# A change to a kernel

A Trainium2 kernel in raw Bass. Each change is traced through the code before it is run; then its result is given, and at the end why.

## The inputs

From the reference program:

~~~python
D_MODEL = 1024
BATCH = 1
SEQ = 1024
DEPTH = 2
DEC_BATCH = 8
DEC_SEQ = 1
PAST_LEN = 1024
PAGE_SIZE = 128
HEAD_DIM = 64
N_A_HEADS = 8
A_WIDTH = N_A_HEADS * HEAD_DIM
N_Q_HEADS = 8
N_KV_HEADS = 2
GQA_GROUP = N_Q_HEADS // N_KV_HEADS
B_WIDTH = N_Q_HEADS * HEAD_DIM
KV_WIDTH = N_KV_HEADS * HEAD_DIM
MIX_WIDTH = A_WIDTH + B_WIDTH
DECAY_LORA = 64
AAA_LORA = 64
GATE_LORA = 160
A_PROJ = 3 * A_WIDTH + DECAY_LORA + AAA_LORA + GATE_LORA
B_PROJ = B_WIDTH + 2 * KV_WIDTH
IN_PROJ = A_PROJ + B_PROJ
WINDOW = 128
BLOCK = WINDOW
WIN_BUF = min(WINDOW, PAST_LEN)
D_FF = -(-8 * D_MODEL // (3 * 256)) * 256
ROPE_THETA = 10000.0
NORM_EPS = 1e-5
LNX_EPS = 64e-5
ATTN_SCALE = HEAD_DIM ** -0.5
kernel_name = "hybrid_rwkv7_swa_sink_decoder_step"
F32 = jnp.float32
~~~

The reference program's inputs, by name, type and shape:

~~~text
x_prompt: float32 [1, 1024, 1024]
x_sample: float32 [8, 1, 1024]
state_rwkv: float32 [2, 8, 8, 64, 64]
state_shift: float32 [2, 8, 1824]
cache_k_win: float32 [2, 8, 128, 2, 64]
cache_v_win: float32 [2, 8, 128, 2, 64]
attn_norm: float32 [2, 1024]
w_in: float32 [2, 1024, 2592]
mu: float32 [2, 1824]
w0: float32 [2, 512]
w_decay_up: float32 [2, 64, 512]
a0: float32 [2, 512]
w_a_up: float32 [2, 64, 512]
w_g_up: float32 [2, 160, 512]
k_k: float32 [2, 512]
k_a: float32 [2, 512]
r_k: float32 [2, 8, 64]
lnx_g: float32 [2, 512]
lnx_b: float32 [2, 512]
sinks: float32 [2, 8]
w_out: float32 [2, 1024, 1024]
ffn_norm: float32 [2, 1024]
w_gate: float32 [2, 1024, 2816]
w_up: float32 [2, 1024, 2816]
w_down: float32 [2, 2816, 1024]
final_norm: float32 [1024]
~~~

## The kernel

This version passes the check below. Parts that the changes do not touch are left out, as marked.

~~~python
from contextlib import ExitStack
import numpy as np
import concourse.bass as bass
from concourse import mybir
F32 = mybir.dt.float32
F32R = mybir.dt.float32r
ALU = mybir.AluOpType
ACT = mybir.ActivationFunctionType
AX = mybir.AxisListType
L = 2
DM = 1024
KT = DM // 128
NP_, NS = 1024, 8
T = NP_ + NS
NC3, CW = 3, T // 3
HD = 64
NPAIR = 4
CH = 64
NCH = NP_ // CH
FF = 2816
NFF = FF // 128
NIN = 21
# ... lines 23 to 35 left out
SCALE = HD ** -0.5
EPS, LNX_EPS = 1e-5, 64e-5
ENGINES = ("tensor", "vector", "scalar", "pool")
# ... lines 39 to 56 left out
        self.at, self.per_round = {}, {}
# ... lines 58 to 74 left out
    def step(self, name=None, ahead=0):
        self.load(self.own, name, ahead)
        return 1
    def also(self, name):
        self.steps.at[self.l, name] = self.total(self.own)
    def mine(self):
        return self.total(self.own)
    def at(self, name, back=0):
        return self.steps.known[0][self.l - back, name] if self.steps.known else 1
# ... lines 84 to 88 left out
    def step(self, name=None):
        self.n += 1
        self.steps.at[self.own, self.n] = None
        self.steps.per_round[self.own] = max(self.n, self.steps.per_round.get(self.own, 0))
        if name is not None:
            self.steps.at[self.own, name] = self.n
        return 1
def chunk_at(steps, own, name, l, c, n=NCH):
    if steps.known is None:
        return 1
    at, per_round = steps.known
    off = name if isinstance(name, int) else at[own, name]
    return l * (n * per_round[own]) + (c * per_round[own] + (CHUNK_CREDIT + off))
def bcast(v, axis, n):
    v = v.unsqueeze(axis)
    shape = list(v.shape)
    shape[axis] = n
    return v.to_broadcast(shape)
# ... lines 107 to 119 left out
HH, HL, PJ = 0, KT * T, 2 * KT * T
EX = PJ + NIN * T
TOTAL = (END - BASE) // 4
RING = TOTAL - 9 * U
FIXED = RING - NCST - 160
def program(nc, d, steps):
    with ExitStack() as ctx:
        fence = ctx.enter_context(nc.sbuf_tensor("fence", [128, (nc.sbuf_bytes_remaining - 64) // 4], F32))
        del fence
        at = lambda name, n, off, dt=F32: nc.alloc_sbuf_tensor_at(name, [128, n], dt, offset=BASE + 4 * off)
# ... lines 130 to 139 left out
        bank = [ctx.enter_context(nc.psum_tensor(f"bank{i}", [128, 512], F32)) for i in range(8)]
# ... lines 141 to 144 left out
        eps_rms, eps_lnx = dpar[:, 16:17], dpar[:, 17:18]
        sp = Space(nc, "f_", (PJ + KT * T, EX))
# ... lines 147 to 150 left out
        sp = Space(nc, "n_", (PJ + KT * T + 6 * T + KT * CW, EX))
# ... lines 152 to 155 left out
        sp = Space(nc, "s_", (EX, FIXED))
# ... lines 157 to 166 left out
        amask, stat = at("a_mask", 256, EX + 2440), at("a_stats", 128, EX + 2696)
        ks = at("a_k_swapped", T, EX + 2824)
        att_tmp = at("a_high_tmp", T, EX + 2824, F32R)
        sel = at("a_select", 512, EX + 3856)
        Kw, Vw, VwT, smd = (at(f"a_{n}", 1024, PJ + 1024 * i)[:, :].rearrange("p (b t) -> p b t", b=8)
                            for i, n in enumerate(("k_window", "v_window", "v_window_t", "scores_dec")))
        qz, pTd, ov = (at(f"a_{n}", 64, EX + 2440 + 64 * i) for i, n in enumerate(("q_dec", "probs_dec_t", "o_dec")))
# ... lines 174 to 186 left out
        bb = at("b_heads", 4 * T, EX)[:, :].rearrange("p (k t) -> p k t", k=4)
# ... lines 188 to 192 left out
        lw_t = at("w_log_decay", 4 * NCH * 65, QT)
        lw = lw_t[:, :].rearrange("p (k n t) -> p k n t", k=4, n=NCH)
# ... lines 195 to 200 left out
        NX = at("c_NX", 4096, EX)[:, :].rearrange("p (f b s) -> p f b s", f=2, b=32)
        pend = at("c_P_end", 64, EX + 4128)[:, :].rearrange("p (k n) -> p k n", k=4)
        hk = at("e_heads_kk", 32, EX + 4192)[:, :].rearrange("p (k h) -> p k h", k=4)
        hr = at("e_heads_r_k", 32, EX + 4256)[:, :].rearrange("p (k h) -> p k h", k=4)
        kdec = at("d_k_heads", 32, EX + 4288)[:, :].rearrange("p (k t) -> p k t", k=4)
        wg = at("e_w_gate_up", 1024, RING + 2048)[:, :].rearrange("p (w n) -> p w n", w=2)
        bdec = at("d_b_heads", 32, EX + 4224)[:, :].rearrange("p (k t) -> p k t", k=4)
        ksq = [at(f"e_k_squared{q}", T, QT + 5 * T - T * q) for q in range(2)]
        e2_t = at("e_exp_up", 4 * NCH * 65, RING)
        e2 = e2_t[:, :].rearrange("p (k n t) -> p k n t", k=4, n=NCH)
        e2_flat = e2_t[:, :].rearrange("p (k m) -> p k m", k=4)
        wda = at("e_w_decay_a", 512, RING + 7168)
        smask = at("e_scan_mask", NCH * 65, RING + 8176)
# ... lines 214 to 224 left out
        k_rows, b_rows = (lo, hi), (hi, lo)
        heads_of = lambda v: v.rearrange("p (g i) -> p g i", g=8)
        yt = [at(f"y_tokens{m}", 512, (PJ + 12 * T + 512 * m, RING + 4608, RING + 6144)[max(m - 2, 0)]) for m in range(5)]
        bv = [at(f"y_bonus_v{m}", 512, (PJ + 12 * T + 1536 + 512 * m, RING + 5120, RING + 5632)[max(m - 2, 0)]) for m in range(5)]
        lgr = at("y_ln_gain", 512, RING + 7168)
# ... lines 230 to 236 stand in the diff
        t1, t2, t3 = ((ta[n], tb[n]) for n in range(3))
        wdec = at("d_decay", 32, FIXED + NCST + 128)[:, :].rearrange("p (k t) -> p k t", k=4)
        rdec = at("d_r_heads", 32, EX + 4192)[:, :].rearrange("p (k t) -> p k t", k=4)
        dy, dyc, dsq, drs, dbp, dbo = (at(f"d_{n}", 32, EX + 3584 + 32 * i) for i, n in enumerate(("y", "centred", "squares", "root", "r_k_k", "bonus")))
        by4 = lambda v: v[:, 0:32].rearrange("p (k t) -> p k t", k=4)
# ... lines 242 to 247 stand in the diff
        TOKENS = (slice(0, 128), slice(128, 256), slice(CW - 128, CW))
        BY_TOKEN = slice(CW, CW + 3)
        out_order = lambda k, c: 2 * k + c if c < 2 else 2 * KT + TURN.index(k)
        out_at = lambda i: divmod(i, 2) if i < 2 * KT else (TURN[i - 2 * KT], 2)
        sem = lambda n: ctx.enter_context(nc.semaphore(n))
        tensor_steps, vector_steps, scalar_steps, pool_steps = (sem(n + "_steps") for n in ENGINES)
        x_in = [sem(f"x_in{c}") for c in range(NC3)]
        const_in, par_in, shift_in, rope_in, keys_in, mask_in, select_in, window_in, lora_in, smask_in, state_in, wg_in, lg_in = (sem(n) for n in (
            "const_in", "par_in", "shift_in", "rope_in", "keys_in", "mask_in", "select_in", "window_in", "lora_in", "smask_in", "state_in", "wg_in", "lg_in"))
# ... lines 257 to 281 left out
        def _(eng):
# ... lines 283 to 302 left out
            for l in e.layers(L):
# ... lines 304 to 333 left out
                for k in range(4):
                    eng.wait_ge(scalar_steps, e.at(f"att_high{k}"))
                    eng.dma_start(kept_tile("att_high_keep", k), att_tmp[:, :].bitcast(F32)).then_inc(att_high_out, e.load("att_high_out", f"att_high_out{k}"))
                    eng.wait_ge(pool_steps, e.at(f"att_low{k}"))
# ... lines 338 to 348 left out
                eng.dma_start(lgr[:, :], row("lgr")).then_inc(lg_in, e.load("lg_in", "lg_in"))
# ... lines 350 to 354 left out
                eng.wait_ge(tensor_steps, e.at(f"y{NCH - 2}"))
                eng.sem_inc(sync_idle, 1)
                fill_dma(l, NIN, wait=False)
                eng.wait_ge(tensor_steps, e.at(f"y{NCH - 1}"))
                fill_dma(l, NIN + 1, wait=False)
                eng.wait_ge(vector_steps, e.at(f"S_new{NCH - 1}"))
# ... lines 361 to 364 left out
                eng.wait_ge(pool_steps, e.at("out_low13"))
                eng.dma_start(x[:, 4:8, 0:2 * CW], kept[:, 4:8, 0:2 * CW]).then_inc(x_back[4], e.load("x_back4", "x_back4"))
                for k in range(NIN + 3, UL + 3 if l < L - 1 else UL):
# ... lines 368 to 370 left out
                    if k == NIN + 9:
                        eng.wait_ge(pool_steps, e.at("out_low23"))
# ... lines 373 to 397 left out
        def _(eng):
            e = Count(steps, "pool")
            eng.sem_inc(pool_steps, CREDIT)
# ... lines 401 to 406 left out
            for l in e.layers(L):
                def att_low(k):
                    eng.wait_ge(scalar_steps, e.at(f"att_high{k}"))
                    v = proj[:, 15 + k, :]
                    eng.tensor_tensor(v.bitcast(F32R), v, att_tmp[:, :].bitcast(F32), ALU.subtract).then_inc(pool_steps, e.step(f"att_low{k}"))
                def k_squared(o):
# ... lines 413 to 417 left out
                    eng.tensor_tensor(ksq[o % 2][:, :], proj[:, 4 + o, :], proj[:, 4 + o, :], ALU.mult).then_inc(pool_steps, e.step(f"ksq{o}"))
# ... lines 419 to 433 left out
                eng.memset(lw[:, :, :, 0], 0.0).then_inc(pool_steps, e.step("lw_zero"))
# ... lines 435 to 437 left out
                for f in range(2):
                    eng.memset(inv[f][:, :], 0.0).then_inc(pool_steps, e.step())
                eng.wait_ge(pool_steps, e.mine())
                for f in range(2):
                    eng.memset(inv[f][:, 0:1024:33], 1.0).then_inc(pool_steps, e.step(f"unit{f}"))
                eng.wait_ge(shift_out, e.at("shift_out"))
                eng.wait_ge(scalar_steps, e.at("exp_down0"))
                eng.tensor_copy(pend, lw[:, :, :, 64]).then_inc(pool_steps, e.step("p_end"))
                eng.wait_ge(vector_steps, e.at("r_down3"))
                eng.memset(St[0], 0.0).then_inc(pool_steps, e.step("S_zero"))
                for h in range(2):
                    eng.wait_ge(pool_steps, e.mine())
                    eng.memset(Tt[64 * h + 32:64 * h + 64, :, :, :, 0:32], 0.0).then_inc(pool_steps, e.step("T12_zero" if h else None))
                eng.wait_ge(pool_steps, e.mine())
                def out_low(c, o):
                    eng.wait_ge(scalar_steps, e.at(f"out_high{c}{o}"))
# ... lines 454 to 465 stand in the diff
                    out_low(1, o)
                eng.wait_ge(vector_steps, e.at("y_n7"))
                fill_low(l, NIN + 1)
                eng.wait_ge(tensor_steps, e.at("yt7"))
                fill_low(l, NIN + 2)
                for k in range(NIN + 3, UL + 3 if l < L - 1 else UL):
                    fill_low(l, k)
                    if k == NIN + 7:
                        for o in range(4):
                            out_low(2, o)
            for c in range(NC3):
                for k in range(1, KT):
                    eng.wait_ge(scalar_steps, e.at(f"nf_sq{c}{k}"))
                    if k > 1:
                        eng.wait_ge(pool_steps, e.mine())
                    eng.tensor_tensor(acc[:, c, :], acc[:, c, :] if k > 1 else sq[:, 0, :], sq[:, k, :], ALU.add).then_inc(pool_steps, e.step(f"nf_sum{c}{k}"))
        @block.scalar
        def _(eng):
# ... lines 484 to 497 left out
            def root(p, c):
                eng.wait_ge(tensor_steps, e.at(f"{p}_ss{c}"))
                a(std[:, c, :], bank[6 + c % 2][:, 0:CW], ACT.Sqrt, bias=eps_rms, scale=1.0 / DM).then_inc(scalar_steps, e.step(f"{p}_std{c}"))
            def token_root(c):
                eng.wait_ge(tensor_steps, e.at(f"nf_ss{c}"))
                a(std[:, c, 0:3], bank[c][:, BY_TOKEN], ACT.Sqrt, bias=eps_rms, scale=1.0 / DM).then_inc(scalar_steps, e.step(f"nf_std{c}"))
            eng.wait_ge(vector_steps, e.at("eps"))
            for l in e.layers(L):
                def high(c):
# ... lines 507 to 510 left out
                    for k in range(KT):
# ... lines 512 to 515 left out
                        a(hh[:, k, cs(c)], x[:, k, cs(c)], ACT.Copy, scale=pc("an", k)).then_inc(scalar_steps, e.step(f"n1_high{c}{k}"))
# ... lines 517 to 538 left out
                def att_exp(i):
                    k0 = 0 if i > 1 else WIN
                    eng.wait_ge(vector_steps, e.at(f"a_negmax{i}"))
                    for j in range(4):
                        v = sm[i % 4][:, j, k0:256]
                        a(v, v, ACT.Exp, bias=st(i, 1, j), accum_out=st(i, 3, j)).then_inc(scalar_steps, e.step())
                    a(st(i, 4, 0, 4), st(i, 2, 0, 4), ACT.Exp).then_inc(scalar_steps, e.step(f"a_exp{i}"))
                def att_scale(i):
                    k0 = 0 if i > 1 else WIN
                    eng.wait_ge(vector_steps, e.at(f"a_recip{i}"))
                    for j in range(1, 4):
                        v = sm[i % 4][:, j, k0:256]
                        a(v, v, ACT.Copy, scale=st(i, 5, j)).then_inc(scalar_steps, e.step(f"a_scaled_high{i}" if j == 3 else None))
# ... lines 552 to 563 left out
                def att_slot(s):
# ... lines 565 to 577 left out
                    if s == DEC_VT:
                        eng.wait_ge(vector_steps, e.at("d_sub"))
                        a(smd[0:8, :, :], smd[0:8, :, :], ACT.Exp).then_inc(scalar_steps, e.step("d_exp"))
                        a(stat[0:8, 8:16], stat[0:8, 0:8], ACT.Exp, bias=par[0:8, PAR["sinkcol"]:PAR["sinkcol"] + 1],
                          scale=-1.0).then_inc(scalar_steps, e.step("d_sinkexp"))
# ... lines 583 to 594 left out
                    if s in HIGH_AT:
                        k = HIGH_AT[s]
                        if k:
                            eng.wait_ge(att_high_out, e.at(f"att_high_out{k - 1}"))
                            eng.wait_ge(pool_steps, e.at(f"att_low{k - 1}"))
# ... lines 600 to 602 left out
                    if s == KK_ROOT:
                        eng.wait_ge(tensor_steps, e.at(f"kk_sum{NC3 - 1}"))
                        for c in range(NC3):
                            a(nrm[0:8, cs(c)], bank[c][0:8, 0:CW], ACT.Sqrt).then_inc(scalar_steps, e.step(f"knorm{c}"))
# ... lines 607 to 625 left out
                eng.wait_ge(pool_steps, e.at("lw_zero"))
# ... lines 627 to 629 left out
                def lora(i):
# ... lines 631 to 634 left out
                    for q in range(2):
                        eng.wait_ge(tensor_steps, e.at(f"lora_part{o}{q}"))
                        a(lw[:, o, 8 * q:8 * q + 8, 1:65], bank[q][:, :].rearrange("p (n t) -> p n t", n=8),
                                 ACT.Sigmoid, bias=pc("w0", o)).then_inc(scalar_steps, e.step(f"lw{o}{q}"))
                        a(bb[:, o, 512 * q:512 * q + 512], bank[3 + q][:, :], ACT.Sigmoid, bias=pc("a0", o)).then_inc(scalar_steps, e.step(f"a{o}{q}"))
                    eng.wait_ge(tensor_steps, e.at(f"lora{o}"))
                    a(lwd[:, o, :], bank[2][:, 0:8], ACT.Sigmoid, bias=pc("w0", o)).then_inc(scalar_steps, e.step())
                    a(bb[:, o, NP_:T], bank[2][:, 8:16], ACT.Sigmoid, bias=pc("a0", o)).then_inc(scalar_steps, e.step(f"lora_ev{o}"))
# ... lines 643 to 645 left out
                    a(at_[i % 2][:, :], bb[:, o, :], ACT.Identity, bias=omka[:, o:o + 1], scale=pc("k_a", o)).then_inc(scalar_steps, e.step(f"a_term{o}"))
# ... lines 647 to 650 left out
                for o in PAIRS:
                    eng.wait_ge(vector_steps, e.at(f"log_sum{o}"))
                    a(e2_flat[:, o, :], lw_flat[:, o, :], ACT.Exp, scale=CDEC).then_inc(scalar_steps, e.step(f"exp_up{o}"))
                    eng.wait_ge(scalar_steps, e.mine())
                    a(lw_flat[:, o, :], lw_flat[:, o, :], ACT.Exp, scale=-CDEC).then_inc(scalar_steps, e.step(f"exp_down{o}"))
                a(wdec, lwd, ACT.Exp, scale=-CDEC).then_inc(scalar_steps, e.step("wdec"))
                eng.wait_ge(vector_steps, e.at("b_dec"))
                for f in range(2):
                    for o in range(4) if f else PAIRS:
                        eng.wait_ge(tensor_steps, e.at(f"X{f}{o}"))
# ... lines 661 to 676 left out
                def keys(n):
# ... lines 678 to 680 left out
                    eng.copy(BKT, bank[2][:, :].rearrange("p (k t) -> p k t", k=4)).then_inc(scalar_steps, e.step(f"bk_ev{n}"))
# ... lines 682 to 689 left out
                                 ).then_inc(scalar_steps, e.step(f"t21_ev{n}_{h}"))
                def y_square(m):
                    eng.wait_ge(vector_steps, e.at(f"y_centred{m}"))
                    if m:
                        eng.wait_ge(vector_steps, e.at(f"y_ss{m - 1}"))
# ... lines 695 to 704 stand in the diff
                for w in range(2):
                    for h in range(2):
                        corner(0, h, w)
                for h in range(2):
                    corner(1, h, 0)
                for n in range(NCH):
# ... lines 711 to 716 left out
                    if n - 1 in SQUARE_AT:
                        y_root(SQUARE_AT[n - 1])
# ... lines 719 to 723 left out
                    if n + 1 < NCH:
# ... lines 725 to 729 left out
                    if n - 1 in (12, 13):
                        eng.wait_ge(vector_steps, e.at("y_gated2"))
                        out_high(0, 2 * n - 26)
                        out_high(0, 2 * n - 25)
                    if n == NCH - 1:
# ... lines 735 to 741 stand in the diff
                                 ).then_inc(scalar_steps, e.step(f"y_ev{n}" if h else None))
                    if n + 2 < NCH:
                        corner(n + 2, 0, 0)
                        corner(n + 2, 1, 0)
                eng.wait_ge(vector_steps, e.at("y_gated5"))
# ... lines 747 to 752 left out
                y_root(7)
# ... lines 754 to 762 left out
                for k in range(KT):
# ... lines 764 to 767 left out
                    if k == 5:
                        eng.wait_ge(tensor_steps, e.at("dn_var"))
                        a(drs[:, 0:32], bank[2][:, 64:96], ACT.Sqrt, bias=eps_lnx, scale=1.0 / HD).then_inc(scalar_steps, e.step("dn_root"))
# ... lines 771 to 773 left out
                def high2(c, k):
                    if k == 0:
                        eng.wait_ge(vector_steps, e.at(f"wo_add{TURN[-1] if c == 2 else KT - 1}{c}"))
                    a(hh[:, k, cs(c)], x[:, k, cs(c)], ACT.Copy, scale=pc("fn", k)).then_inc(scalar_steps, e.step(f"n2_high{c}{k}"))
# ... lines 778 to 828 left out
            for c in range(NC3):
                for k in range(KT):
                    eng.wait_ge(vector_steps, e.at(f"ff{NR - 1}_add{c}{k}", back=1))
                    if c:
                        eng.wait_ge(pool_steps, e.at(f"nf_sum{c - 1}{max(k, 1)}"))
# ... lines 834 to 838 left out
        def _(eng):
# ... lines 840 to 842 left out
            def inverse(p, c):
                eng.wait_ge(scalar_steps, e.at(f"{p}_std{c}"))
                eng.reciprocal(rstd[:, c, :], std[:, c, :]).then_inc(vector_steps, e.step(f"{p}_recip{c}"))
# ... lines 846 to 849 left out
            def token_inverse(l, c):
                eng.wait_ge(scalar_steps, e.at(f"nf_std{c}", back=e.l - l))
                eng.reciprocal(rstd[:, c, 0:3], std[:, c, 0:3]).then_inc(vector_steps, e.step(f"nf_recip{c}", ahead=l - e.l))
# ... lines 853 to 858 left out
            eng.memset(eps_lnx, LNX_EPS).then_inc(vector_steps, e.step("eps"))
            for l in e.layers(L):
                eng.wait_ge(par_in, 16 * (l + 1))
                ts(negkk, par[:, PAR["k_k"]:PAR["k_k"] + 4], -1.0, None, ALU.mult).then_inc(vector_steps, e.step())
                ts(omka, par[:, PAR["k_a"]:PAR["k_a"] + 4], -1.0, 1.0, ALU.mult, ALU.add).then_inc(vector_steps, e.step())
# ... lines 864 to 871 left out
                def sums(c):
                    for k in range(1, KT):
# ... lines 874 to 876 left out
                        tt(acc[:, c, :], acc[:, c, :] if k > 1 else sq[:, 0, :], sq[:, k, :], ALU.add).then_inc(vector_steps, e.step(f"n1_sum{c}" if k == KT - 1 else None))
# ... lines 878 to 889 left out
                def shifted(u):
                    k = ORDER[u]
                    eng.wait_ge(vector_steps, e.at(f"shift_dif{k}"))
                    stt(proj[:, k, 1:NP_], dif[:, 0:NP_ - 1], par[:, PAR["mu"] + k:PAR["mu"] + k + 1], proj[:, k, 1:NP_],
                        ALU.mult, ALU.add).then_inc(vector_steps, e.step(f"shifted{k}"))
                def edges(first, last, name):
# ... lines 896 to 903 left out
                    tt(edge[:, w], edge[:, w], bcast(mu, 2, 8), ALU.mult).then_inc(vector_steps, e.step())
                    eng.wait_ge(vector_steps, e.mine())
                    tt(proj[:, w, NP_:T], raw9[:, w, 1:9], edge[:, w], ALU.add).then_inc(vector_steps, e.step(name))
                def rope(p, c):
# ... lines 908 to 916 left out
                    tt(qt, qt, rt[:, :], ALU.add).then_inc(vector_steps, e.step(f"rq_add{p}{c}"))
                st = lambda i, w, n=4: stat[:, 32 * (i % 4) + 4 * w:32 * (i % 4) + 4 * w + n]
                sink_of = lambda i: par[:, PAR["sink"] + 4 * (i % 2):PAR["sink"] + 4 * (i % 2) + 4]
                def att_denominator(i):
                    k0 = 0 if i > 1 else WIN
                    eng.wait_ge(scalar_steps, e.at(f"a_exp{i}"))
                    tt(st(i, 3), st(i, 3), st(i, 4), ALU.add).then_inc(vector_steps, e.step())
                    eng.wait_ge(vector_steps, e.mine())
                    eng.reciprocal(st(i, 5), st(i, 3)).then_inc(vector_steps, e.step(f"a_recip{i}"))
# ... lines 926 to 928 left out
                def att_scores(i):
# ... lines 930 to 935 left out
                    for h in range(2):
                        stt(sm[i % 4][:, h:h + 3:2, k0:256], bank[h][:, :].rearrange("p (j t) -> p j t", j=2)[:, :, k0:256], SCALE,
                            bcast(amask[:, k0:256], 1, 2), ALU.mult, ALU.add).then_inc(vector_steps, e.step(f"a_sc{i}" if h else None))
                    eng.wait_ge(vector_steps, e.mine())
                    eng.tensor_reduce(st(i, 0), sm[i % 4][:, :, k0:256], AX.X, ALU.max).then_inc(vector_steps, e.step())
# ... lines 941 to 953 left out
                bcol = lambda v: bcast(v, 2, 128)
                def dec_scores():
# ... lines 956 to 960 left out
                    eng.tensor_reduce(dm, smd[0:8], AX.X, ALU.max).then_inc(vector_steps, e.step())
# ... lines 962 to 965 left out
                def dec_probs():
                    eng.wait_ge(scalar_steps, e.at("d_exp"))
                    eng.tensor_reduce(dd, smd[0:8], AX.X, ALU.add).then_inc(vector_steps, e.step())
                    eng.wait_ge(scalar_steps, e.at("d_sinkexp"))
                    eng.wait_ge(vector_steps, e.mine())
                    tt(dd, dd, stat[0:8, 8:16], ALU.add).then_inc(vector_steps, e.step())
                    eng.wait_ge(vector_steps, e.mine())
                    eng.reciprocal(dr, dd).then_inc(vector_steps, e.step())
# ... lines 974 to 977 left out
                def heads_kk():
                    eng.wait_ge(tensor_steps, e.at("d_place"))
                    tt(hk, heads, bcast(kkv, 2, 8), ALU.mult).then_inc(vector_steps, e.step())
                    eng.wait_ge(vector_steps, e.mine())
                    tt(hk, hk, bcast(kkv, 2, 8), ALU.mult).then_inc(vector_steps, e.step("heads_kk"))
                    tt(hr, heads, bcast(par[:, PAR["r_k"]:PAR["r_k"] + 4], 2, 8), ALU.mult).then_inc(vector_steps, e.step("heads_r_k"))
                def kk_recip(c):
# ... lines 985 to 987 left out
                    eng.reciprocal(nrm[0:8, cs(c)], nrm[0:8, cs(c)]).then_inc(vector_steps, e.step(f"kk_recip{c}"))
# ... lines 989 to 1032 left out
                def log_sum(o):
                    eng.wait_ge(scalar_steps, e.at(f"lw{o}1"))
                    eng.wait_ge(pool_steps, e.at("lw_zero"))
                    eng.wait_ge(smask_in, e.at("smask_in"))
                    eng.tensor_tensor_scan(lw_flat[:, o, :], smask[:, :], lw_flat[:, o, :], 0.0, ALU.mult, ALU.add).then_inc(vector_steps, e.step(f"log_sum{o}"))
# ... lines 1038 to 1074 left out
                def eliminate(f, first, last):
                    N, W = elim[f], inv[f][:, :].rearrange("p (t s) -> p t s", t=32)
                    for j in range(first, last):
# ... lines 1078 to 1080 left out
                        tt(pr, bcast(N[:, 32 * j + j + 1:32 * j + 32], 2, done), bcast(W[:, j, 0:done], 1, left), ALU.mult).then_inc(vector_steps, e.step())
                        eng.wait_ge(vector_steps, e.mine())
                        tt(W[:, j + 1:32, 0:done], W[:, j + 1:32, 0:done], pr, ALU.add).then_inc(vector_steps, e.step(f"gone{f}_{j}"))
# ... lines 1084 to 1094 left out
                eng.wait_ge(pool_steps, e.at("unit1"))
                eliminate(0, 0, 31)
                eng.wait_ge(vector_steps, e.mine())
                eng.wait_ge(pool_steps, e.at("p_end"))
                blocks_out(0, every, 1, "T_out01")
                def grams(n):
                    for h in range(2):
# ... lines 1102 to 1104 left out
                        tt(GM[n % 2][:, h], bank[h][:, :].rearrange("p (k t) -> p k t", k=4), bcast(c_("gram"), 1, 4), ALU.mult
                           ).then_inc(vector_steps, e.step(f"gram{n}" if h else None))
                def y_centre(m):
                    v = heads_of(yt[m % 5][:, :])
                    eng.wait_ge(scalar_steps, e.at(f"y_ev{2 * m + 1}"))
                    if m:
                        eng.wait_ge(vector_steps, e.at(f"y_centred{m - 1}"))
                    eng.tensor_reduce(ymu[:, :], v, AX.X, ALU.add).then_inc(vector_steps, e.step(f"y_mu{m}"))
                    eng.wait_ge(vector_steps, e.at(f"y_mu{m}"))
# ... lines 1114 to 1133 stand in the diff
                    tt(z[:, :], z[:, :], bv[m % 5][:, :], ALU.add).then_inc(vector_steps, e.step(f"y_n{m}"))
                def y_gate(m):
                    for o in range(4):
                        v = proj[:, 4 + o, 128 * m:128 * m + 128]
                        eng.wait_ge(tensor_steps, e.at(f"yt{m}"))
                        stt(v, bank[2][:, 128 * o:128 * o + 128], pc("lb", o), v, ALU.add, ALU.mult).then_inc(vector_steps, e.step(f"y_gated{m}" if o == 3 else None))
                def bonus_v(m):
                    eng.wait_ge(scalar_steps, e.at(f"v_ev{2 * m}"))
                    if m == 0:
# ... lines 1143 to 1149 stand in the diff
                corner_out(0)
                bonus_v(0)
                for h in range(2):
                    blocks_out(0, block_rows(h, 0), 0, f"T_out0{h}0")
                for n in range(NCH):
# ... lines 1155 to 1166 left out
                    if n + 1 < NCH:
                        grams(n + 1)
                    if 0 < n < 5:
                        eliminate(1, FIRST[2 * n - 1], FIRST[2 * n])
                    elif n == 5:
                        eng.wait_ge(vector_steps, e.at("gone1_30"))
                        blocks_out(1, every, 1, "T_out11")
# ... lines 1174 to 1180 stand in the diff
                        y_centre(CENTRE_AT[n])
                    eng.wait_ge(tensor_steps, e.at(f"s3_{n}"))
                    if n:
                        eng.wait_ge(tensor_steps, e.at(f"y{n - 1}"))
                        eng.wait_ge(vector_steps, e.at(f"S_new{n - 1}"))
                    else:
                        eng.wait_ge(pool_steps, e.at("S_zero"))
                    tt(St[1 - n % 2], bank[6][:, 256:512].rearrange("p (k t) -> p k t", k=4), St[n % 2], ALU.add).then_inc(vector_steps, e.step(f"S_add{n}"))
                    eng.wait_ge(vector_steps, e.at(f"S_add{n}"))
                    tt(St[1 - n % 2], St[1 - n % 2], bcast(pend[:, :, n], 2, 64), ALU.mult).then_inc(vector_steps, e.step(f"S_new{n}"))
                    if n == 0:
# ... lines 1192 to 1199 stand in the diff
                def dec_in(i, j):
                    p = 2 * i + j
                    if i:
                        eng.wait_ge(vector_steps, e.at(f"dec_y0{j}"))
                    tt(t1[j], SD[:, p], col(nkk[:, p, NP_:T]), ALU.mult).then_inc(vector_steps, e.step(f"dp_sa_in{i}{j}"))
# ... lines 1205 to 1212 left out
                def dec_state(i):
                    for j in range(2):
                        eng.wait_ge(vector_steps, e.at(f"dp_sab{i}{j}"))
                        tt(SD[:, 2 * i + j], SD[:, 2 * i + j], t3[j], ALU.add).then_inc(vector_steps, e.step(f"dp_half{i}{j}"))
                    for j in range(2):
                        eng.wait_ge(vector_steps, e.at(f"dp_half{i}{j}"))
                        tt(SD[:, 2 * i + j], SD[:, 2 * i + j], t1[j], ALU.add).then_inc(vector_steps, e.step(f"dp_new{i}{j}"))
# ... lines 1220 to 1222 left out
                def dec_y(i):
# ... lines 1224 to 1226 left out
                    for j in range(2):
                        eng.wait_ge(vector_steps, e.at(f"dp_y_of{i}{j}"))
                        eng.tensor_reduce(by4(dy)[:, 2 * i + j, :], t3[j], AX.X, ALU.add).then_inc(vector_steps, e.step(f"dec_y{i}{j}"))
                def dec_bonus():
                    tt(dbp[:, :], rdec[:, :, :].rearrange("p k t -> p (k t)"), kdec[:, :, :].rearrange("p k t -> p (k t)"), ALU.mult).then_inc(vector_steps, e.step())
                    eng.wait_ge(vector_steps, e.mine())
                    tt(by4(dbp), by4(dbp), bcast(par[:, PAR["r_k"]:PAR["r_k"] + 4], 2, 8), ALU.mult).then_inc(vector_steps, e.step("dn_r_k_k"))
                def dec_squares():
# ... lines 1235 to 1238 left out
                    tt(by4(dyc), by4(dyc), bcast(par[:, PAR["lg"]:PAR["lg"] + 4], 2, 8), ALU.mult).then_inc(vector_steps, e.step("dn_gain"))
                    tt(by4(dbo), by4(bank[2][:, 32:64]), proj[:, 8:12, NP_:T], ALU.mult).then_inc(vector_steps, e.step("dn_bonus_v"))
                    eng.wait_ge(vector_steps, e.mine())
                    tt(by4(dbo), by4(dbo), bcast(par[:, PAR["lb"]:PAR["lb"] + 4], 2, 8), ALU.add).then_inc(vector_steps, e.step("dn_bias"))
                def dec_out():
                    eng.wait_ge(scalar_steps, e.at("dn_root"))
                    eng.reciprocal(drs[:, :], drs[:, :]).then_inc(vector_steps, e.step())
# ... lines 1246 to 1248 left out
                    tt(dyc[:, :], dyc[:, :], dbo[:, :], ALU.add).then_inc(vector_steps, e.step())
                    eng.wait_ge(vector_steps, e.mine())
                    tt(proj[:, 4:8, NP_:T], by4(dyc), proj[:, 4:8, NP_:T], ALU.mult).then_inc(vector_steps, e.step("dn_out"))
                def add_out(k, c):
# ... lines 1253 to 1255 left out
                    tt(x[:, k, cs(c)], bank[OUT_BANKS[out_order(k, c) % 3]][:, 0:CW], x[:, k, cs(c)], ALU.add).then_inc(vector_steps, e.step(f"wo_add{k}{c}"))
                def sum2(k, c):
# ... lines 1258 to 1261 left out
                    tt(acc[:, c, :], acc[:, c, :], sqk[:, p % 2 if c == 2 else c, :], ALU.add).then_inc(vector_steps, e.step(f"n2_sum{k}{c}"))
# ... lines 1263 to 1289 left out
                y_norm(6)
                y_centre(7)
                y_gate(6)
# ... lines 1293 to 1296 left out
                y_norm(7)
                dec_in(0, 1)
                y_gate(7)
# ... lines 1300 to 1360 left out
                for i in range(NR):
# ... lines 1362 to 1374 left out
                    for c in range(NC3):
                        for k in range(KT):
# ... lines 1377 to 1382 left out
                            tt(x[:, k, cs(c)], bank[(DOWN_LAST if i == NR - 1 else DOWN)[n % (4 if i == NR - 1 else 2)]][:, 0:CW], x[:, k, cs(c)], ALU.add
# ... lines 1384 to 1402 left out
        def _(eng):
# ... lines 1404 to 1413 left out
            def token_spread(c):
                for w in range(3):
                    last = mm(bank[c][:, TOKENS[w]], bcast(rstd[:, c, w], 1, 128), ident, start=True, stop=True)
# ... lines 1417 to 1431 left out
            for l in e.layers(L):
# ... lines 1433 to 1528 left out
                def kk_sum(o):
                    eng.wait_ge(pool_steps, e.at(f"ksq{o}"))
# ... lines 1531 to 1617 left out
                def system(f):
                    for o in range(4) if f else PAIRS:
# ... lines 1620 to 1632 left out
                        last.then_inc(tensor_steps, e.step(f"X{f}{o}"))
# ... lines 1634 to 1640 left out
                    for o in range(4):
                        for h in range(2):
                            last = mm(bank[h][:, 128 * o:128 * o + 128], bk_of(o, n)[HEAD[h]], ar_of(HEAD[h], o, n),
                                      start=True, stop=True)
                    last.then_inc(tensor_steps, e.step(f"g{n}"))
# ... lines 1646 to 1653 stand in the diff
                def values(n):
                    if n:
                        eng.wait_ge(scalar_steps, e.at(f"v_ev{n - 1}"))
                        eng.wait_ge(vector_steps, e.at(f"y_bv{n // 2 - 1}"))
                    for o in range(4):
# ... lines 1659 to 1706 left out
                    if i > 4:
                        eng.wait_ge(scalar_steps, e.at(f"gate_ev{i - 5}"))
                    out = bank[3 + i % 5][:, 0:CW]
                    mm(out, wg[:, 0, oc], proj[:, 13, cs(i // 4)], start=True, stop=False)
                    mm(out, wg[:, 1, oc], proj[:, 14, cs(i // 4)], start=False, stop=True).then_inc(tensor_steps, e.step(f"gate{i}"))
# ... lines 1712 to 1718 stand in the diff
                eng.wait_ge(scalar_steps, e.at("ctok_ev"))
                grams(0)
                keys(0)
                values(0)
                corner(0, 0, 0)
# ... lines 1724 to 1727 left out
                eng.wait_ge(pool_steps, e.at("T12_zero"))
                eng.wait_ge(pool_steps, e.at("S_zero"))
                corner(1, 0, 0)
                corner(1, 1, 0)
                for n in range(NCH):
                    q, more, bh = n % 2, n + 1 < NCH, b_rows[n % 2]
# ... lines 1734 to 1741 left out
                    if more:
# ... lines 1743 to 1752 left out
                    if more:
# ... lines 1754 to 1756 left out
                    eng.wait_ge(scalar_steps, e.at(f"bk_ev{n}"))
# ... lines 1758 to 1763 left out
                    if more:
# ... lines 1765 to 1768 left out
                    if more:
                        eng.wait_ge(vector_steps, e.at(f"gram{n + 1}"))
                    for o in range(4):
                        for h in range(2):
                            mm(y_of(h, o), r_dn(o)[HEAD[h], tk(n)], St[q][HEAD[h], o, :], start=(o == 0), stop=False, skip_group_check=True)
                    for o in range(4):
# ... lines 1775 to 1783 stand in the diff
                            corner(n + 2, 0, 0)
                        from_values(n + 1)
                        if n + 2 < NCH:
                            corner(n + 2, 1, 0)
# ... lines 1788 to 1798 left out
                def out_column(k, c):
# ... lines 1800 to 1804 left out
                    if k == (TURN[0] if c == 2 else 0):
                        eng.wait_ge(scalar_steps, e.at(f"out_high{c}3"))
                        eng.wait_ge(pool_steps, e.at(f"out_low{c}3"))
# ... lines 1808 to 1810 left out
                tokens_back(6)
                out_column(0, 0)
                eng.wait_ge(vector_steps, e.at("y_gated6"))
                tokens_back(7)
                eng.wait_ge(vector_steps, e.at(f"S_new{NCH - 1}"))
                eng.wait_ge(scalar_steps, e.at(f"y_ev{NCH - 1}"))
# ... lines 1817 to 1861 left out
                for i in range(NR):
# ... lines 1863 to 1884 left out
                    for c in range(NC3):
                        eng.wait_ge(vector_steps, e.at(f"ff{i}_low1{c}"))
                        for k in range(KT):
# ... lines 1888 to 1899 left out
                            if i == NR - 1 and l == L - 1 and c:
                                e.l += 1
                                if k == 4:
                                    eng.wait_ge(pool_steps, e.at(f"nf_sum{c - 1}{KT - 1}"))
# ... lines 1904 to 1911 left out
            eng.wait_ge(pool_steps, e.at(f"nf_sum{NC3 - 1}{KT - 1}"))
# ... lines 1913 to 1915 left out
def _consts():
# ... lines 1917 to 1933 left out
    put("centre", np.eye(128) - (h[:, None] == h[None, :]) / HD)
# ... lines 1935 to 1945 left out
    S = np.zeros((2, 2, 128, 128), np.float32)
# ... lines 1947 to 1957 left out
    smask = np.ones((128, NCH, 65), np.float32)
# ... lines 1959 to 1967 left out
def _lay_out(i):
# ... lines 1969 to 2001 left out
    z["lgr"] = np.repeat(A["lnx_g"].reshape(L, 1, 512), 128, 1)
# ... lines 2003 to 2038 left out
~~~

## The check

Each version is built for the chip and then run in the instruction-level simulator with its race detector on. The run must end, and the outputs must be finite and agree with the reference within bounds. A version can fail by a data race, a semaphore race, a deadlock, NaN or inf, wrong values, a read of memory that it has not written, or a refusal by the build. The simulator fills memory that was never written with NaN and refuses most reads of bytes that still belong to an earlier tile. The race detector takes semaphore waits and drains, with what follows from them, as order. Queue order serves between TensorE's matmuls and transposes, except in the row-tile case below; on another engine it does not order a compute instruction's write after an earlier compute instruction's read, whatever the distance. It also counts as data races, when nothing orders them, two engines on one PSUM bank and 32-partition quadrant, reads included; two matmuls from different row tiles of one tiling mode into one bank and quadrant; and two Pool instructions in which different Q7 cores both read or both write the same 16 partitions, the cores being counted from each operand's start partition. A wait on an engine's compute instruction covers its earlier compute instructions. Most reads of SBUF or PSUM bytes last written under another tensor's name are refused, padding included.

## Change 1, to the kernel above

~~~diff
--- before.py
+++ after.py
@@ -230,7 +230,8 @@
         ysq = at("y_squares", 512, RING + 7680)
         yn = [at(f"y_normed{q}", 512, RING + 8192 + 512 * q) for q in range(2)]
         ctok = at("y_bonus", 64, EX + 4320)[:, :].rearrange("p (m g) -> p m g", m=8)
-        ymu, yss = at("y_mean", 8, EX + 4384), at("y_root", 8, EX + 4392)
+        ymu = at("y_mean", 8, EX + 4384)
+        yss = [at(f"y_root{q}", 8, (EX + 4392, EX + 4256)[q]) for q in range(2)]
         SD = at("states", 2048, EX)[:, :].rearrange("p (k b i) -> p k b i", k=4, b=8)
         ta, tb = ([at(f"d_t{n}_{q}", 512, off + 512 * n)[:, :].rearrange("p (b i) -> p b i", b=8) for n in range(3)]
                   for q, off in (("a", EX + 2048), ("b", QT)))
@@ -242,6 +243,8 @@
         CENTRE_AT = {7: 0, 8: 1, 9: 2, 10: 3, 11: 4, 12: 5, 14: 6}
         SQUARE_AT = {8: 0, 9: 1, 10: 2, 11: 3, 12: 4, 13: 5, 15: 6}
         NORM_AT = {9: 0, 10: 1, 11: 2, 12: 3, 13: 4, 14: 5}
+        BACK_AT = {10: 0, 11: 1, 12: 2, 13: 3, 14: 4, 15: 5}
+        LOOP_NORMS = len(NORM_AT)
         OUT_BANKS = (0, 1, 3)
         NORMED = (0, 3, 6, 9, 12, 14, 14, 14)
         ROOT2_AT = {4: 0}
@@ -454,12 +457,32 @@
                     eng.wait_ge(tensor_steps, e.at(f"bkt{11 + 2 * c}"))
                     eng.tensor_tensor(hl[:, o, cs(c)], proj[:, 4 + o, cs(c)], hh[:, o, cs(c)].bitcast(F32), ALU.subtract).then_inc(pool_steps, e.step(f"out_low{c}{o}"))
                 kept_low = d["att_keep"].rearrange("p (k t) -> p k t", k=4)
-                for c in range(NC3):
+                def y_norm(m):
+                    z = yn[m % 2]
+                    eng.wait_ge(vector_steps, e.at(f"y_rs{m}"))
+                    if m == 0:
+                        eng.wait_ge(lg_in, e.at("lg_in"))
+                        eng.wait_ge(vector_steps, e.at("T_out110"))
+                    if m > 1:
+                        eng.wait_ge(tensor_steps, e.at(f"yt{m - 2}"))
+                    eng.tensor_tensor(heads_of(z[:, :]), heads_of(yt[m % 5][:, :]), bcast(yss[m % 2][:, :], 2, HD), ALU.mult).then_inc(pool_steps, e.step(f"y_scaled{m}"))
+                    eng.wait_ge(pool_steps, e.at(f"y_scaled{m}"))
+                    eng.tensor_tensor(z[:, :], z[:, :], lgr[:, :], ALU.mult).then_inc(pool_steps, e.step(f"y_gain{m}"))
+                    eng.wait_ge(pool_steps, e.at(f"y_gain{m}"))
+                    eng.tensor_tensor(z[:, :], z[:, :], bv[m % 5][:, :], ALU.add).then_inc(pool_steps, e.step(f"y_n{m}"))
+                def low_back(c):
                     eng.wait_ge(tensor_steps, e.at(f"bkt{11 + 2 * c}"))
                     eng.dma_start(hl[:, 4:8, cs(c)], kept_low[:, :, cs(c)]).then_inc(att_back[c], e.load(f"att_back{c}", f"att_back{c}"))
-                    if c == 0:
-                        for o in range(4):
-                            out_low(c, o)
+                for m in range(3):
+                    y_norm(m)
+                low_back(0)
+                y_norm(3)
+                low_back(1)
+                y_norm(4)
+                y_norm(5)
+                for o in range(4):
+                    out_low(0, o)
+                low_back(2)
                 eng.sem_inc(pool_idle, 1)
                 fill_low(l, NIN)
                 for o in range(4):
@@ -695,10 +718,10 @@
                     a(ysq[:, :], yt[m % 5][:, :], ACT.Square).then_inc(scalar_steps, e.step(f"y_sq{m}"))
                 def y_root(m):
                     eng.wait_ge(vector_steps, e.at(f"y_ss{m}"))
-                    a(yss[:, :], yss[:, :], ACT.Sqrt, bias=eps_lnx, scale=1.0 / HD).then_inc(scalar_steps, e.step(f"y_rt{m}"))
+                    a(yss[m % 2][:, :], yss[m % 2][:, :], ACT.Sqrt, bias=eps_lnx, scale=1.0 / HD).then_inc(scalar_steps, e.step(f"y_rt{m}"))
                 def out_high(c, o):
                     eng.copy(hh[:, o, cs(c)], proj[:, 4 + o, cs(c)]).then_inc(scalar_steps, e.step(f"out_high{c}{o}"))
-                a(yss[:, 0:1], eps_lnx, ACT.Sqrt).then_inc(scalar_steps, e.step("root_table"))
+                a(yss[0][:, 0:1], eps_lnx, ACT.Sqrt).then_inc(scalar_steps, e.step("root_table"))
                 eng.wait_ge(pool_steps, e.at("S_zero"))
                 values(0)
                 keys(0)
@@ -735,7 +758,7 @@
                         y_root(SQUARE_AT[n])
                     eng.wait_ge(tensor_steps, e.at(f"y{n}"))
                     if n in (10, 12, 14):
-                        eng.wait_ge(vector_steps, e.at(f"y_n{n // 2 - 5}"))
+                        eng.wait_ge(pool_steps, e.at(f"y_scaled{n // 2 - 5}"))
                     of_head = yt[n // 2 % 5][HEAD[n % 2], :].rearrange("p (k h i) -> p h k i", k=4, h=2)
                     for h in range(2):
                         eng.copy(of_head[:, h], bank[1 if h else 5 - n % 2][HEAD[n % 2], 0:256].rearrange("p (k i) -> p k i", k=4)
@@ -1114,20 +1137,18 @@
                     stt(v, bcast(ymu[:, :], 2, HD), -1.0 / HD, v, ALU.mult, ALU.add).then_inc(vector_steps, e.step(f"y_centred{m}"))
                 def y_variance(m):
                     eng.wait_ge(scalar_steps, e.at(f"y_sq{m}"))
-                    if m:
-                        eng.wait_ge(vector_steps, e.at(f"y_n{m - 1}"))
-                    eng.tensor_reduce(yss[:, :], heads_of(ysq[:, :]), AX.X, ALU.add).then_inc(vector_steps, e.step(f"y_ss{m}"))
+                    if m > 1:
+                        eng.wait_ge(pool_steps, e.at(f"y_scaled{m - 2}"))
+                    eng.tensor_reduce(yss[m % 2][:, :], heads_of(ysq[:, :]), AX.X, ALU.add).then_inc(vector_steps, e.step(f"y_ss{m}"))
+                def y_inverse(m):
+                    eng.wait_ge(scalar_steps, e.at(f"y_rt{m}"))
+                    eng.reciprocal(yss[m % 2][:, :], yss[m % 2][:, :]).then_inc(vector_steps, e.step(f"y_rs{m}"))
                 def y_norm(m):
                     z = yn[m % 2]
-                    eng.wait_ge(scalar_steps, e.at(f"y_rt{m}"))
-                    eng.reciprocal(yss[:, :], yss[:, :]).then_inc(vector_steps, e.step(f"y_rs{m}"))
-                    if m == 0:
-                        eng.wait_ge(lg_in, e.at("lg_in"))
-                        eng.wait_ge(vector_steps, e.at("T_out110"))
-                    if m > 1:
-                        eng.wait_ge(tensor_steps, e.at(f"yt{m - 2}"))
+                    y_inverse(m)
+                    eng.wait_ge(tensor_steps, e.at(f"yt{m - 2}"))
                     eng.wait_ge(vector_steps, e.at(f"y_rs{m}"))
-                    tt(heads_of(z[:, :]), heads_of(yt[m % 5][:, :]), bcast(yss[:, :], 2, HD), ALU.mult).then_inc(vector_steps, e.step(f"y_scaled{m}"))
+                    tt(heads_of(z[:, :]), heads_of(yt[m % 5][:, :]), bcast(yss[m % 2][:, :], 2, HD), ALU.mult).then_inc(vector_steps, e.step(f"y_scaled{m}"))
                     eng.wait_ge(vector_steps, e.at(f"y_scaled{m}"))
                     tt(z[:, :], z[:, :], lgr[:, :], ALU.mult).then_inc(vector_steps, e.step(f"y_gain{m}"))
                     eng.wait_ge(vector_steps, e.at(f"y_gain{m}"))
@@ -1143,7 +1164,7 @@
                         eng.wait_ge(scalar_steps, e.at("ctok_ev"))
                         eng.wait_ge(scalar_steps, e.at(f"gate_ev{4 * NC3 - 1}"))
                     if m > 4:
-                        eng.wait_ge(vector_steps, e.at(f"y_n{m - 5}"))
+                        eng.wait_ge(pool_steps, e.at(f"y_n{m - 5}"))
                     tt(heads_of(bv[m % 5][:, :]), heads_of(bank[3][:, :]), bcast(ctok[:, m, :], 2, HD), ALU.mult).then_inc(vector_steps, e.step(f"y_bv{m}"))
                 FIRST = (0, 0, 5, 9, 12, 15, 19, 23, 27, 31)
                 grams(0)
@@ -1174,7 +1195,7 @@
                     elif n == 7:
                         blocks_out(1, block_rows(1, 0), 0, "T_out110")
                     if n in NORM_AT:
-                        y_norm(NORM_AT[n])
+                        y_inverse(NORM_AT[n])
                     if n in SQUARE_AT:
                         y_variance(SQUARE_AT[n])
                     if n in CENTRE_AT:
@@ -1192,8 +1213,8 @@
                         blocks_in_high(1, 0)
                     if n % 2 and n + 1 < NCH:
                         bonus_v((n + 1) // 2)
-                    if n in NORM_AT:
-                        y_gate(NORM_AT[n])
+                    if n in BACK_AT:
+                        y_gate(BACK_AT[n])
                 col = lambda v: bcast(v, 2, 64)
                 banked = lambda b: bank[b][:, :].rearrange("p (b i) -> p b i", b=8)
                 iib = bcast(II, 1, 8)
@@ -1646,8 +1667,8 @@
                 def keys(n):
                     if n:
                         eng.wait_ge(scalar_steps, e.at(f"bk_ev{n - 1}"))
-                    if n - 2 in NORM_AT:
-                        eng.wait_ge(vector_steps, e.at(f"y_gated{NORM_AT[n - 2]}"))
+                    if n - 2 in BACK_AT:
+                        eng.wait_ge(vector_steps, e.at(f"y_gated{BACK_AT[n - 2]}"))
                     for o in range(4):
                         last = mm(bank[2][:, 128 * o:128 * o + 128], bk_of(o, n), ident, is_transpose=True, start=True, stop=True)
                     last.then_inc(tensor_steps, e.step(f"bkt{n}"))
@@ -1712,7 +1733,10 @@
                 eng.wait_ge(scalar_steps, e.at(f"gate_ev{4 * NC3 - 1}"))
                 eng.wait_ge(vector_steps, e.at("r_down3"))
                 def tokens_back(m):
-                    eng.wait_ge(vector_steps, e.at(f"y_n{m}"))
+                    if m < LOOP_NORMS:
+                        eng.wait_ge(pool_steps, e.at(f"y_n{m}"))
+                    else:
+                        eng.wait_ge(vector_steps, e.at(f"y_n{m}"))
                     for o in range(4):
                         last = mm(bank[2][:, 128 * o:128 * o + 128], yn[m % 2][:, 128 * o:128 * o + 128], ident, is_transpose=True, start=True, stop=True)
                     last.then_inc(tensor_steps, e.step(f"yt{m}"))
@@ -1775,9 +1799,12 @@
                         for h in range(2):
                             last = mm(y_of(h, o), GM[q][:, h, o, 64:128], AV[q][:, h, o, :], start=False, stop=(o == 3), skip_group_check=True)
                     last.then_inc(tensor_steps, e.step(f"y{n}"))
-                    if n in NORM_AT:
-                        eng.wait_ge(scalar_steps, e.at(f"bk_ev{n + 1}"))
-                        tokens_back(NORM_AT[n])
+                    if n in BACK_AT:
+                        if more:
+                            eng.wait_ge(scalar_steps, e.at(f"bk_ev{n + 1}"))
+                        else:
+                            eng.wait_ge(vector_steps, e.at(f"y_gated{BACK_AT[n] - 1}"))
+                        tokens_back(BACK_AT[n])
                     if more:
                         corner(n + 1, 1, 1)
                         if n + 2 < NCH:
~~~

### Trace

1. The diff in order.
   - `yss` becomes two tiles of 8 words, at EX+4392 and EX+4256.
   - `BACK_AT` (10..15 → 0..5) and `LOOP_NORMS` = 6 are added.
   - Pool gains `y_norm` for m = 0..5, and `low_back`/`out_low(0, o)` are reordered around it.
   - ScalarE `y_root`, `root_table` and the `yt` reuse wait are changed.
   - VectorE's `y_norm` is split into `y_inverse` and a tail used for m = 6, 7; `y_variance`, `bonus_v` and `y_gate` change waits or trips.
   - TensorE `keys` and `tokens_back` follow `BACK_AT`, with a last-trip branch.

2. Does the new tile at EX+4256..4264 hit live data?
   - `bdec` is EX+4224..4256, `kdec` is EX+4288..4320, `ctok` is EX+4320..4384 and `pend` ends at EX+4192. Only `hr` (EX+4256..4288) and `sel` (EX+3856..4368) overlap.
   - `hr` is made after `d_place`, and `bonus_v(0)` waits `ctok_ev` before the loop. The consumer of `hr` is left out, but its name and place put it before `ctok`.
   - The first write is `y_variance(1)` at n=9, a full 8-column reduce under its own name, so Sqrt, reciprocal and Pool read written bytes.
   - In the next layer `hr` is rewritten after `d_place`, which follows every `tokens_back` on TensorE. The `sel` load's waits are left out; `kdec` and `rdec` share `sel`'s bytes and are used at least as late.

3. Are the new Pool operands legal? `yn`, `yt`, `yss`, `lgr` and `bv` are all fp32 SBUF tiles over 128 partitions from partition 0. The Trainium skill's GPSIMD page says core k works on partitions 16k..16k+15 and that consecutive Pool instructions are not ordered across cores. Here core mappings agree, and `y_scaled` → `y_gain` → `y_n` also carry explicit waits. Nothing touches PSUM.

4. Are Pool's inputs ready?
   - `y_rs{m}` is issued on VectorE at n = m+9 and completes after earlier VectorE work, since a wait covers earlier instructions.
   - `y_centred{m}` ran at n = 7..12 for m = 0..5, and `y_bv{m}` at n = 2m-1 (m=5: n=9, before `y_rs5` at n=14).
   - `lg_in` and `T_out110` are waited at m=0, so the first write to `yn` keeps both guards the VectorE form had. For m>1, `yt{m-2}` frees the slot.

5. `yss` reuse.
   - m=0: `y_ss0` n=8, `y_rt0`, `y_rs0` n=9, Pool reads `yss[0]`.
   - m=2: `y_variance(2)` at n=10 waits Pool `y_scaled0`. m=3 at n=11 waits `y_scaled1`.
   - m=6 at n=15 waits `y_scaled4`, and m=7 waits `y_scaled5`.
   - `y_root(m)` waits `y_ss{m}` and `y_inverse(m)` waits `y_rt{m}`, so each in-place step is chained. Dropping the `y_n{m-1}` wait leaves `ysq`: `y_square(m)` waits `y_ss{m-1}`.

6. `yt` and `bv` reuse.
   - ScalarE overwrites `yt[0]`, `yt[1]`, `yt[2]` at n=10, 12, 14 after Pool `y_scaled0`, `1`, `2`; `y_centre(5)` follows `y_ev11`, hence also that wait.
   - `bonus_v(5)`, `(6)`, `(7)` at n=9, 11, 13 wait Pool `y_n0`, `1`, `2`. All three writes follow the last Pool read.

7. Can Pool's order deadlock?
   - `y_norm(0)`, `(1)` need n=9, 10 reciprocals. `y_norm(2)` needs `y_rs2` (n=11) and `yt0` (end of TensorE trip 10).
   - `low_back(0)` needs `bkt11`. The copy `bk_ev11` is waited at the end of trip 10, so it is already issued.
   - `y_norm(3)` needs `y_rs3` (n=12) and `yt1` (trip 11); `low_back(1)` needs `bkt13`, produced before the wait on `bk_ev13` at trip 12.
   - `y_norm(4)` needs `y_rs4` (n=13) and `yt2`; `y_norm(5)` needs `y_rs5` (n=14) and `yt3`.
   - `out_low(0, o)` needs `out_high0{o}`, which ScalarE makes in trips 13 and 14 after `y_gated2` (VectorE trip 12). `low_back(2)` needs `bkt15`, ready by trip 14.

8. Can the back-waits close a cycle?
   - VectorE n=9, `bonus_v(5)`: needs `y_n0`, which needs `y_rs0` earlier in that same trip. It proceeds.
   - VectorE n=12, `y_variance(4)`: needs `y_scaled2`, which needs n=11 and TensorE trip 10.
   - n=15, `y_variance(6)`: needs `y_scaled4`, behind `low_back(1)`; `bkt13` is from trip 12.
   - n=15, `y_gate(5)`: needs `yt5`, from `y_n5`, whose inputs are `y_rs5` and `yt3`. It does not wait for `out_low`, which stands later on Pool. The waits point backward.

9. Bank 2.
   - Trip 10: `tokens_back(0)` writes after `bk_ev11`, and `keys(12)` waits `y_gated0` (12-2=10 in `BACK_AT`).
   - Trip 14: after `bk_ev15`, `tokens_back(4)`. Trip 15 has no next keys, so the new branch waits `y_gated4`; VectorE's read is over before `tokens_back(5)` writes.
   - After the loop, `tokens_back(6)` waits VectorE `y_n6`, issued after `y_gate(5)` on that queue, so the wait covers the last read. Then `y_gated6` precedes `tokens_back(7)`. TensorE lines between are partly left out.

10. The tail. `y_norm(6)` waits `yt4` and `y_norm(7)` waits `yt5`, so `yn` is free. Pool still waits `y_n7` on `vector_steps`, and m=7 is still VectorE's. `tokens_back` selects Pool for m<6 and VectorE otherwise, matching the incrementing engine. `out_low03` is later but still waited by `out_column(0, 0)`.

11. Do ring refills overwrite tiles Pool still reads? Ring tiles are `yt[3]`, `yt[4]`, `bv[2..4]`, `lgr` and `yn`. The slot size is left out.
    - Fill NIN+1 waits `y15`. TensorE reached it after `tokens_back(4)` at trip 14, which waited Pool `y_n4`. So Pool's uses of m = 0..4 are finished for that fill and later ones.
    - Fill NIN waits only `y14`, which still follows `y_n3`; Pool's m=4 and m=5 reads may be live then. If a slot is 1024 words, the load of fill NIN goes to RING+0..1024, below these tiles; the size is not printed.
    - The last `lgr` reader is VectorE `y_gain7`, which follows `yt5` and thus Pool `y_n5`.

12. Arithmetic. The formula keeps its order: scale, gain, add, with the same reciprocal of the same root. Each m meets its own `yss[m % 2]`, `yn[m % 2]` and `bv[m % 5]`.

13. Weighing. The riskiest new access is Pool reading `yss[m % 2]` while VectorE reduces into it two blocks later; the wait on `y_scaled{m-2}` closes it. The bank 2 handover at the last trip is closed by `y_gated4`. What remains open lies in left-out lines (the `sel` load, the ring slot size). The forecast is that the run ends with agreeing outputs.

Verdict before the run: it passes the check (chance of passing: 83 in 100).

### Result

The version passed the check. It also gave the right result on a Trainium2 chip.

## Why change 1 passed

A near version failed with a data race:

~~~text
PsumBankConflict: PSUM bank conflict (core 0): PE WRITE(bank2) and the earlier DVE READ(bank2) both use PSUM bank 2, partitions 0-31, and nothing orders them: the earlier instruction is DVE instruction #684 and engine PE is only synchronized with DVE instructions through #680.
[cut]
~~~

From that version to this one:

~~~diff
--- before.py
+++ after.py
@@ -1801,5 +1801,8 @@
                     last.then_inc(tensor_steps, e.step(f"y{n}"))
                     if n in BACK_AT:
-                        eng.wait_ge(scalar_steps, e.at(f"bk_ev{min(n + 1, NCH - 1)}"))
+                        if more:
+                            eng.wait_ge(scalar_steps, e.at(f"bk_ev{n + 1}"))
+                        else:
+                            eng.wait_ge(vector_steps, e.at(f"y_gated{BACK_AT[n] - 1}"))
                         tokens_back(BACK_AT[n])
                     if more:
~~~

The weak place is bank 2 at the last trip. `y_gate` on VectorE reads bank 2; `tokens_back` on TensorE overwrites it.

In the kernel before the change, `tokens_back` waited for `y_n{m}` on `vector_steps`. VectorE made `y_n{m}` after the previous `y_gate`, so that wait covered the read. Now Pool makes `y_n0` to `y_n5`, and a wait on `pool_steps` says nothing about `y_gate(m-1)`.

For trips 11 to 14 the gap is closed through `keys`: `keys(n+1)` waits for `y_gated{BACK_AT[n - 1]}`, and `tokens_back` follows its `bk_ev{n + 1}`. At trip 15 no `keys(16)` exists. `eng.wait_ge(vector_steps, e.at(f"y_gated{BACK_AT[n] - 1}"))` gives `y_gated4` there.

The near version waited for `bk_ev{min(n + 1, NCH - 1)}`, which at trip 15 is `bk_ev15`, already waited for at trip 14. `keys(15)` behind it waited only for `y_gated3`. The message reports a PE write and an earlier DVE read on bank 2, the reader being #684 and PE synchronized through #680. The pair is likely `tokens_back(5)` and `y_gate(4)`; the gap of four fits the four `stt` of one `y_gate`. The rule, two engines on one bank and quadrant without order, is in the message; the PSUM page calls it a hardware error.

The trace in hindsight. Step 9 decided it: trip 15 "has no next keys, so the new branch waits `y_gated4`", exactly the line the near version lacked. Step 13 ranked another access as riskiest but still listed this handover as closed.

Step 11 is false in "Ring tiles are `yt[3]`, `yt[4]`, `bv[2..4]`": the index is `max(m-2, 0)`, so `bv[2]` sits at PJ+12T+2560 and only `bv[3]` and `bv[4]` are in the ring. Nothing hangs on it.

Step 2 rested on left-out lines for the `sel` load, step 9 for TensorE's lines after the loop, and step 11 guessed a ring slot of 1024 words. The pass settles those doubts for the check; the correct chip run agrees but proves no ordering.

To carry over. When a producer moves to another engine, list what waits on its old semaphore also covered by queue order, here the previous `y_gate` read of bank 2, and check a replacement on every trip, especially the last, where a neighbouring `keys` call no longer exists.
